# A change to a kernel

A Trainium2 kernel in raw Bass. Each change is traced through the code before it is run; then its result is given, and at the end why.

## The inputs

From the reference program:

~~~python
D_MODEL = 1024
BATCH = 1
SEQ = 1024
DEPTH = 1
SSD_HEADS = 8
SSD_HEAD_DIM = 64
SSD_INNER = SSD_HEADS * SSD_HEAD_DIM
SSD_GROUPS = 2
SSD_STATE = 128
SSD_CONV = 4
SSD_CHUNK = 128
SSD_XBC = SSD_INNER + 2 * SSD_GROUPS * SSD_STATE
DT_MIN = 0.001
DT_MAX = 0.1
MLA_HEADS = 8
MLA_NOPE = 64
MLA_ROPE = 32
MLA_QK = MLA_NOPE + MLA_ROPE
MLA_V = 64
MLA_Q_RANK = 256
MLA_KV_RANK = 128
MLA_INNER = MLA_HEADS * MLA_V
ROPE_THETA = 10000.0
ATTN_BLOCK = 128
MAX_POS_OFFSET = 4096
D_MIX = SSD_INNER + MLA_INNER
IN_SPLITS = (SSD_INNER, SSD_XBC, SSD_HEADS, MLA_Q_RANK, MLA_KV_RANK, MLA_ROPE)
D_IN_PROJ = sum(IN_SPLITS)
MOE_GROUPS = 4
MOE_EXPERTS_PER_GROUP = 8
MOE_EXPERTS = MOE_GROUPS * MOE_EXPERTS_PER_GROUP
MOE_TOP_K = 2
MOE_FF = 256
N_MOD = 6
EPS = 1e-6
kernel_name = "hymba_ssd_mla_hmoe_block"
~~~

The reference program's inputs, by name, type and shape:

~~~text
x: float32 [1, 1024, 1024]
c: float32 [1, 1024]
positions: int32 [1, 1024]
ada_w: float32 [1, 1024, 6144]
ada_b: float32 [1, 6144]
pre_norm_mix: float32 [1, 1024]
post_norm_mix: float32 [1, 1024]
pre_norm_ffn: float32 [1, 1024]
post_norm_ffn: float32 [1, 1024]
w_in: float32 [1, 1024, 1960]
conv_w: float32 [1, 4, 1024]
conv_b: float32 [1, 1024]
dt_bias: float32 [1, 8]
a_log: float32 [1, 8]
d_skip: float32 [1, 8]
ssd_norm: float32 [1, 512]
q_norm: float32 [1, 256]
w_uq: float32 [1, 256, 8, 96]
kv_norm: float32 [1, 128]
w_ukv: float32 [1, 128, 8, 128]
mla_out_norm: float32 [1, 512]
w_out: float32 [1, 1024, 1024]
w_group_router: float32 [1, 1024, 4]
b_group_router: float32 [1, 4]
w_expert_router: float32 [1, 1024, 32]
b_expert_router: float32 [1, 4, 8]
w_gate: float32 [1, 32, 1024, 256]
w_up: float32 [1, 32, 1024, 256]
w_down: float32 [1, 32, 256, 1024]
~~~

## The kernel

This version passes the check below. Parts that the changes do not touch are left out, as marked.

~~~python
import math
from contextlib import ExitStack
import numpy as np
import concourse.bass as bass
from concourse import mybir
F32 = mybir.dt.float32
BF16 = mybir.dt.bfloat16
I32 = mybir.dt.int32
ALU = mybir.AluOpType
ACT = mybir.ActivationFunctionType
AX_X = mybir.AxisListType.X
P = 128
# ... lines 13 to 18 left out
def hybrid_block(nc, x, c, positions, ada_w, ada_b, pre_norm_mix, post_norm_mix, pre_norm_ffn,
# ... lines 20 to 22 left out
    _, T, D = x.shape
    NT = T // P
    KC = D // P
    H = dt_bias.shape[1]
    TAPS, CH = conv_w.shape[1:]
    NCT = CH // P
    IN_SSD = ssd_norm.shape[1]
# ... lines 30 to 32 left out
    RQ, MH, QK = w_uq.shape[1:]
    RKV = w_ukv.shape[1]
# ... lines 35 to 37 left out
    ROPE = QK - NOPE
    HR = ROPE // 2
    QC = RQ // P
    REST = H + RQ + RKV + ROPE
    NG, EPG = b_expert_router.shape[1:]
# ... lines 43 to 46 left out
    HALF = 512
    NH2 = T // HALF
    SCALE = QK ** -0.5
    ctx = ExitStack()
    with ctx:
# ... lines 52 to 54 left out
        def keep(name, shape, dt=F32):
            n = int(np.prod(shape[1:])) * (2 if dt == BF16 else 4)
            t = nc.alloc_sbuf_tensor_at(name, shape, dt, offset=at[0])
            at[0] += (n + 31) // 32 * 32
            return t
        ident = keep("ident", [P, P])
        ones = keep("ones", [P, P])
# ... lines 62 to 67 left out
        G1 = keep("G1", [P, D])
        A2 = keep("A2", [P, D])
# ... lines 70 to 79 stand in the diff
        conv_col = keep("conv_col", [P, (TAPS + 1) * NCT])
        pos_i = keep("pos_i", [NT, P], I32)
        pos_f = keep("pos_f", [NT, P])
        pos_col = keep("pos_col", [P, NT])
# ... lines 84 to 90 left out
        assert at[0] - FRONT >= 4 * D
        dtb = keep("dtb", [P, H])
        a_row = keep("a_row", [P, H])
        dsk = keep("dsk", [P, H])
        qn_col = keep("qn_col", [P, QC])
        kvn_col = keep("kvn_col", [P, 1])
        minus_half = keep("minus_half", [P, NT])
# ... lines 98 to 104 stand in the diff
        row_inv = keep("row_inv", [P, 2, NT // 2, 2])
        HT = P // 2
# ... lines 107 to 117 left out
        def place(name, off, shape, dt=F32):
            return nc.alloc_sbuf_tensor_at(name, shape, dt, offset=REGION + off)
        W_IN_B = KC * w_in.shape[2] * 4
        R_A = 0
        R_HT = W_IN_B
        R_X = R_HT + KC * T * 4
        R_Z = R_X + (NCT * (T + PAD) * 4 + 31) // 32 * 32
        R_U = R_Z + NT * IN_SSD * 4
# ... lines 126 to 140 stand in the diff
        ada_row = place("ada_row", R_U, [1, 2 * D])
        uq_nope = place("uq_nope", R_S + 8192, [P, QC, MH, NOPE])
        uq_pe = place("uq_pe", R_S + 12288, [P, QC, MH, ROPE])
        uk_nope = place("uk_nope", R_S, [P, MH, NOPE])
        uv_w = place("uv_w", R_S + 2048, [P, MH, V])
# ... lines 146 to 189 left out
        before = front("before", 2176, [P, NT, E])
# ... lines 191 to 234 left out
        PS = ctx.enter_context(nc.psum_tensor("PS", [P, 8, HALF], F32))
        BANK = [PS[:, i, :] for i in range(8)]
        def on_pe(t):
            return sum(1 for v in PE_TILES if v < t)
        def pe_sum(t):
            n = PE_TILES.index(t) % 4 * 2
# ... lines 241 to 247 stand in the diff
            kpeT_done kpe_act kpe_dve kpe_copied pad_zeroed qpe_done qpeT_done qpe_act qpe_dve v_done v_read
            qk_done max_done exp_done pT_done pT_dve pT_act pv_done inv_done o_copied oT_done o_read dt_pos dt_exp a_exp adt_done cums_done cums_read cums_exp ssd_xT ssd_cb ssd_rows
# ... lines 250 to 263 stand in the diff
            kpeT_done kpe_act kpe_dve kpe_copied pad_zeroed qpe_done qpeT_done qpe_act qpe_dve v_done v_read w_up_loaded trig_done c_sq_done angle_done""".split()
        S.update({new: S[old] for new, old in zip(LATE, EARLY, strict=False)})
        assert len(LATE) <= len(EARLY)
        block_in = nc.Block()
        block = block_in.__enter__()
# ... lines 269 to 286 stand in the diff
        GROUPS = UNITS // (2 * QUAD)
        QPE = MH * ROPE
# ... lines 289 to 301 left out
        def _(sp):
            def load_ada(n):
                part, k = n // KC, n % KC
# ... lines 305 to 339 stand in the diff
                sp.dma_start(uq_pe[:, k, :, :], uq_v[:, k, :, NOPE:]).then_inc(S["w_up_loaded"], 16)
            sp.dma_start(uk_nope[:, :, :], w_ukv[0][:, :, 0:NOPE]).then_inc(S["w_up_loaded"], 16)
# ... lines 342 to 344 left out
            sp.dma_start(w_r[:, :, 0:NG], w_group_router[0].rearrange("(p k) n -> p k n", k=KC)).then_inc(S["w_r_loaded"], 16)
            sp.dma_start(w_r[:, :, NG:], w_expert_router[0].rearrange("(p k) n -> p k n", k=KC)).then_inc(S["w_r_loaded"], 16)
        pool_steps = [0]
        def inverse_root(pool, q, t, ready, value, n=1, done="rstd_done"):
            pool.wait_ge(ready, value)
            pool_steps[0] += 1
            pool.tensor_scalar(rstd[:, q:q + n, t], stat[:, q:q + n, t], EPS, None, ALU.add).then_inc(S["pool_step"], 1)
            pool.wait_ge(S["pool_step"], pool_steps[0])
# ... lines 353 to 355 left out
        def _(pool):
            def link(ins):
                pool_steps[0] += 1
                ins.then_inc(S["pool_step"], 1)
                pool.wait_ge(S["pool_step"], pool_steps[0])
# ... lines 361 to 383 left out
            for t_, v_ in ((G1, post_norm_mix), (A2, pre_norm_ffn), (G2, post_norm_ffn)):
                pool.dma_start(t_[:, :], rows(v_[0])).then_inc(S["rows_loaded"], 16)
# ... lines 386 to 395 left out
            pool.wait_ge(S["kpe_act"], NH2)
            pool.wait_ge(S["kpe_dve"], NH2)
# ... lines 398 to 418 left out
            pool.wait_ge(S["a_exp"], 1)
            link(pool.tensor_tensor(f(adt), f(dt_all), a_row[:, :].unsqueeze(1).to_broadcast([P, NT, H]), ALU.mult))
# ... lines 421 to 441 stand in the diff
                act.wait_ge(S[f"x_loaded{t}"], 16)
                if t:
                    act.wait_ge(S["sq_done"], t)
                act.activation(junk[:, :], x_in[t][:, :], ACT.Square, scale=D ** -0.5,
                               accum_out=stat[:, 0, t:t + 1]).then_inc(S["sq_done"], 1)
            def raw_half(t):
                act.wait_ge(S["xT_done"], t + 1)
                act.activation(hT[:, 0:KC // 2, t * P:(t + 1) * P], BANK[t % 2 * 2].rearrange("p (k n) -> p k n", n=P), ACT.Copy)\
                    .then_inc(S["hT_act"], 1)
            def hT_half(t):
                act.wait_ge(S["xT_done"], t + 1)
                for k in range(KC // 2):
                    last = act.activation(hT[:, k, t * P:(t + 1) * P], BANK[t % 2 * 2][:, k * P:(k + 1) * P],
                                          ACT.Identity, scale=A1[:, k:k + 1], bias=B1[:, k:k + 1])
                last.then_inc(S["hT_act"], 1)
            def unit_of(n):
                hh, ct = n // NCT, n % NCT
                act.wait_ge(S["unit_done"], n + 1)
                act.activation(xbc[:, ct, PAD + hh * HALF:PAD + (hh + 1) * HALF], BANK[4 + n % 4][:, :],
                               ACT.Copy).then_inc(S["unit_act"], 1)
            for t in range(FIRST):
                mean_square(t)
            for t in range(FIRST):
                raw_half(t)
            act.wait_ge(S["mod1_ready"], 1)
            act.wait_ge(S["hT_act"], FIRST)
            act.wait_ge(S["hT_dve"], FIRST)
# ... lines 469 to 474 stand in the diff
            hT_half(5)
            unit_of(0)
            hT_half(6)
            hT_half(7)
# ... lines 479 to 483 left out
            def latent_T(t):
                act.wait_ge(S["cT_done"], t + 1)
                cols, b = slice(t * P, (t + 1) * P), latent_bank(t)
                for k in range(QC):
                    act.activation(cT[:, k, cols], BANK[b][:, k * P:(k + 1) * P], ACT.Copy, scale=qn_col[:, k:k + 1])
                act.activation(cT[:, QC, cols], BANK[b][:, QC * P:RKC * P], ACT.Copy,
                               scale=kvn_col[:, :]).then_inc(S["cT_read"], 1)
            for t in range(NT):
# ... lines 492 to 494 left out
                act.activation(zs[:, t, :], BANK[t % 2][:, 0:IN_SSD], ACT.Silu).then_inc(S["z_read"], 1)
# ... lines 496 to 506 left out
            for hh in range(NH2):
                half = slice(hh * HALF, (hh + 1) * HALF)
# ... lines 509 to 534 left out
            act.activation(a_row[:, :], a_row[:, :], ACT.Exp).then_inc(S["a_exp"], 1)
            for st in range(UNITS + 1):
# ... lines 537 to 550 left out
                if st >= 1 and unit(st - 1)[1] >= QUAD:
# ... lines 552 to 555 left out
                    act.activation(probsT[g % 4][:, HALF:n], BANK[5][:, 0:n - HALF], ACT.Copy).then_inc(S["pT_act"], 1)
        step_dve = [0]
        @block.vector
        def _(dve):
            step = step_dve
            def mark(ins):
                step[0] += 1
                ins.then_inc(S["dve_step"], 1)
                return step[0]
            def link(ins):
                dve.wait_ge(S["dve_step"], mark(ins))
# ... lines 567 to 570 left out
            def raw_half(t):
                dve.wait_ge(S["xT_done"], t + 1)
                dve.tensor_copy(hT[:, KC // 2:, t * P:(t + 1) * P], BANK[t % 2 * 2 + 1].rearrange("p (k n) -> p k n", n=P))\
                    .then_inc(S["hT_dve"], 1)
            def ada_chunk(n):
                part, k = n // KC, n % KC
# ... lines 577 to 584 stand in the diff
                                                   ALU.mult, ALU.add)
                ins.then_inc(S["ada_step"], 1)
                if k < KC - 1:
                    dve.wait_ge(S["ada_step"], n + 1)
# ... lines 589 to 591 left out
            raw_half(1)
            normed(2)
# ... lines 594 to 619 stand in the diff
                    last = dve.tensor_scalar(hT[:, k, t * P:(t + 1) * P],
                                             BANK[t % 2 * 2 + 1][:, (k - KC // 2) * P:(k - KC // 2 + 1) * P],
                                             A1[:, k:k + 1], B1[:, k:k + 1], ALU.mult, ALU.add)
# ... lines 623 to 630 stand in the diff
            wide = [P, NT, HR]
            link(dve.tensor_tensor(ang[:, :, :], inv_freq[:, :].unsqueeze(1).to_broadcast(wide),
                                   pos_col[:, :].unsqueeze(2).to_broadcast(wide), ALU.mult))
# ... lines 634 to 642 left out
            def add_bias_row(part):
                dve.wait_ge(S["ada_step"], (part + 1) * KC)
                dve.wait_ge(S["ada_row_loaded"], 16 * part)
                dve.tensor_tensor(acc[0:1, :], acc[0:1, :], ada_row[0:1, :], ALU.add).then_inc(S["acc_ready"], 1)
            def mod_rows(part):
                dve.wait_ge(S["rows_loaded"], 48)
                first, second = ((G1, B2), (A2, G2))[part - 1]
# ... lines 650 to 656 stand in the diff
                        ins = dve.scalar_tensor_tensor(o, b, 1.0, o, ALU.add, ALU.mult)
# ... lines 658 to 665 stand in the diff
                hh, ct = n // NCT, n % NCT
                if n % 2:
                    dve.wait_ge(S["unit_done"], n + 1)
                    dve.tensor_copy(xbc[:, ct, PAD + hh * HALF:PAD + (hh + 1) * HALF], BANK[4 + n % 4][:, :])\
                        .then_inc(S["unit_dve"], 1)
                    for _ in range(2):
                        ada_chunk(done)
                        done += 1
                        if done % KC == 0:
                            add_bias_row(done // KC - 1)
# ... lines 676 to 682 stand in the diff
                    dve.wait_ge(S["conv_silu"], ct - 1)
                if ct == 0:
                    dve.wait_ge(S["unit_act"], NH2 * NCT // 2)
                w = lambda j: conv_col[:, j * NCT + ct:j * NCT + ct + 1]
                o = conv_tmp[ct % 2][:, :]
                link(dve.tensor_scalar(o, xbc[:, ct, PAD:], w(PAD), conv_col[:, TAPS * NCT + ct:TAPS * NCT + ct + 1],
# ... lines 689 to 694 left out
            def latent(t):
                dve.wait_ge(S["rstd_done"], NT + t + 1)
                cols = slice(t * P, (t + 1) * P)
# ... lines 698 to 701 left out
            for t in range(NT):
                dve.wait_ge(S["rest_done"], t + 1)
                dve.tensor_copy(dt_raw[:, t, :], BANK[6 + t % 2][:, 0:H])
                dve.tensor_copy(u2[:, t, :], BANK[6 + t % 2][:, H:REST]).then_inc(S["rest_read"], 1)
# ... lines 706 to 736 left out
            for hh in range(NH2):
                half = slice(hh * HALF, (hh + 1) * HALF)
                for p in range(PAIRS):
                    dve.wait_ge(S["kn_done"], hh * PAIRS + p + 1)
                    dve.tensor_copy(kT[2 * p + 1][nope_rows(1), half], BANK[2 + p][nope_rows(1), :]).then_inc(S["kn_dve"], 1)
# ... lines 742 to 754 left out
                if hh == NH2 - 1:
                    dve.wait_ge(S["fold_pe"], 1)
                    dve.tensor_copy(modc[:, :], BANK[4][:, 0:2 * KC]).then_inc(S["fold_dve"], 1)
# ... lines 758 to 763 left out
            for st in range(UNITS + 5):
# ... lines 765 to 769 left out
                if st == 0:
                    dve.wait_ge(S["fold_pe"], 2)
                    dve.wait_ge(S["fold_dve"], 1)
                    dve.tensor_tensor(rb_row[:, :], BANK[5][:, 0:NG + E], rb_row[:, :], ALU.add).then_inc(S["fold_dve"], 1)
# ... lines 774 to 796 left out
        def _(pe):
            pe.wait_ge(S["masks_made"], 1)
            def x_T(t):
                pe.wait_ge(S["xn_done"], t + 1)
                if t >= 2:
# ... lines 802 to 837 stand in the diff
                for q in range(4):
                    b = 2 + q % 2
                    if (part - 1) * 4 + q >= 2:
# ... lines 841 to 869 stand in the diff
                pe.wait_ge(S["cn_done"], t + 1)
                if t >= NT - 2:
                    pe.wait_ge(S["z_read"], NT)
                elif t >= 2:
                    pe.wait_ge(S["cT_read"], t - 1)
                for k in range(RKC):
                    last = pe.transpose(BANK[latent_bank(t)][:, k * P:(k + 1) * P], c_n[:, k, t * P:(t + 1) * P], ident[:, :])
                last.then_inc(S["cT_done"], 1)
            pe.wait_ge(S["win_rest_loaded"], 32)
# ... lines 879 to 886 stand in the diff
                    pe.wait_ge(S["rest_read"], t - 1)
                elif t == 0:
# ... lines 889 to 895 stand in the diff
                    mod_sum(2)
# ... lines 897 to 899 left out
            pe.wait_ge(S["mod_rows_ready"], 4 * (PARTS - 1))
# ... lines 901 to 919 left out
            def router_row():
                pe.wait_ge(S["v_read"], NT)
                pe.wait_ge(S["w_r_loaded"], 32)
# ... lines 923 to 973 left out
            pe.wait_ge(S["kpe_act"], NH2)
            pe.wait_ge(S["kpe_dve"], NH2)
# ... lines 976 to 982 left out
            for st in range(UNITS + 5):
                if st < UNITS:
# ... lines 985 to 992 left out
                    for c0 in range(0, (i + 1) * P, HALF):
                        c1 = min(c0 + HALF, (i + 1) * P)
# ... lines 995 to 1011 left out
                if 2 <= st <= UNITS + 1 and st % 2:
                    g = st - 2
                    p, i, _ = unit(g)
# ... lines 1015 to 1065 left out
        with nc.Block() as block:
            @block.sync
            def _(sp):
# ... lines 1069 to 1096 left out
                sp.wait_ge(S["lg_done"], NT)
# ... lines 1098 to 1133 left out
            def _(pool):
# ... lines 1135 to 1173 left out
                pool.wait_ge(S["idx_read"], 1)
# ... lines 1175 to 1199 left out
            def _(pe):
# ... lines 1201 to 1203 left out
                pe.matmul(BANK[7][:, 0:NH], ones[:, :], adt_f, start=True, stop=True).then_inc(S["cums_done"], 1)
# ... lines 1205 to 1256 left out
                def cat_T_of(t):
# ... lines 1258 to 1261 left out
                    if t >= 3:
                        pe.wait_ge(S["lg_read"], t - 2)
# ... lines 1264 to 1280 left out
                def h2_T_of(t):
# ... lines 1282 to 1284 left out
                    if t:
                        pe.wait_ge(S["lg_read"], t)
# ... lines 1287 to 1289 left out
                def route(t):
                    pe.wait_ge(S["h2T_act"], t + 1)
                    pe.wait_ge(S["h2T_dve"], t + 1)
                    for k in range(KC):
                        last = pe.matmul(BANK[4][:, 0:NG + E], h2_T[:, k, :], w_r[:, k, :], start=(k == 0), stop=(k == KC - 1))
                    last.then_inc(S["lg_done"], 1)
# ... lines 1296 to 1328 left out
                pe.wait_ge(S["rt_both"], NT - 1)
                pe.matmul(BANK[1][:, 0:(NT - 1) * E], tri_lt[:, :], both[:, 0:NT - 1, :].rearrange("p t e -> p (t e)"), start=True, stop=False)
                pe.matmul(BANK[1][:, 0:(NT - 1) * E], ones[:, :], before[:, 0:NT - 1, :].rearrange("p t e -> p (t e)"), start=False, stop=True)\
                    .then_inc(S["rank_early"], 1)
                h2_T_of(NT - 1)
                route(NT - 1)
                pe.wait_ge(S["rt_both"], NT)
# ... lines 1336 to 1338 left out
                pe.matmul(BANK[3][:, 0:E], ones[:, :], before[:, NT - 1, :], start=False, stop=True).then_inc(S["ranks_done"], 1)
                for j in range(2):
                    pe.wait_ge(S["slots_done"], j + 1)
# ... lines 1342 to 1345 left out
                last.then_inc(S["idx_done"], 1)
# ... lines 1347 to 1370 left out
                def hidden_T(n):
                    if n:
                        pe.wait_ge(S["th_read"], FC * n)
                    for k in range(FC):
                        pe.wait_ge(S["hid_done"], FC * n + k + 1)
                        pe.transpose(BANK[HID_BANK[k]][:, 0:P], hid[n % 2][:, k, :], ident[:, :]).then_inc(S["th_done"], 1)
# ... lines 1377 to 1422 left out
            def _(act):
# ... lines 1424 to 1454 left out
                def out_square(t):
# ... lines 1456 to 1459 left out
                    act.activation(junk[:, :], PS[:, 6:8, :].rearrange("p a n -> p (a n)"),
                                   ACT.Square, scale=D ** -0.5, accum_out=stat[:, 5, t:t + 1]).then_inc(S["yo_sq"], 1)
# ... lines 1462 to 1467 left out
                def h2T_half(t):
                    act.wait_ge(S["h2T_done"], t + 1)
                    if t:
                        act.wait_ge(S["lg_done"], t)
                    act.activation(h2_T[:, 0:KC // 2, :], BANK[4].rearrange("p (k n) -> p k n", n=P), ACT.Copy)\
                        .then_inc(S["h2T_act"], 1)
# ... lines 1474 to 1493 left out
                act.wait_ge(S["route_act"], 1)
                act.activation(g_ex[:, :, :], g_ex[:, :, :], ACT.Exp).then_inc(S["router_exp"], 1)
                act.wait_ge(S["route_act"], 2)
                act.activation(e2[:, :], e2[:, :], ACT.Exp).then_inc(S["router_exp"], 1)
# ... lines 1498 to 1510 left out
                def y_of(n):
# ... lines 1512 to 1515 left out
                    act.activation(y_e[b][:, 0:HALF], BANK[5], ACT.Copy).then_inc(S["ye_act"], 1)
# ... lines 1517 to 1525 left out
                def nearer_down(n, w):
                    if n:
                        act.wait_ge(S["dn_done"], n)
                    act.activation(near_dn[0][:, :], w[:, 2 * KC * FF + 0 * D:2 * KC * FF + 1 * D], ACT.Copy).then_inc(S["near_dn_act"], 1)
# ... lines 1530 to 1552 left out
                for t in range(NT):
                    if t + 1 < NT and t + 1 not in PE_TILES:
                        scaled(t + 1)
                    if t in PE_TILES:
                        act.wait_ge(S["ysum_pe"], PE_TILES.index(t) + 1)
# ... lines 1558 to 1564 left out
            def _(dve):
                def link(ins):
                    step_dve[0] += 1
                    ins.then_inc(S["dve_step"], 1)
                    dve.wait_ge(S["dve_step"], step_dve[0])
# ... lines 1570 to 1588 left out
                def cb_of(ch):
                    dve.wait_ge(S["ssd_b"], ch + 1)
                    dve.tensor_tensor(cb[ch % 2][:, :, :], BANK[1][:, G * P:2 * G * P].rearrange("p (g l) -> p g l", g=G),
                                      tri[:, :].unsqueeze(1).to_broadcast([P, G, P]), ALU.mult).then_inc(S["ssd_cbm"], 1)
# ... lines 1593 to 1761 left out
                        dve.tensor_scalar(rev[:, :], iota_row[:, 0:E], -1.0, 64.0, ALU.mult, ALU.add).then_inc(S["rev_made"], 1)
# ... lines 1763 to 1775 left out
                dve.tensor_tensor(g_ex[:, :, :], logits[:, :, 0:NG], wide(g_max, NG), ALU.subtract).then_inc(S["route_act"], 1)
                dve.tensor_tensor(e2[:, :], m2[:, :], m1[:, :], ALU.subtract).then_inc(S["route_act"], 1)
# ... lines 1778 to 1802 left out
                dve.tensor_scalar(idx_i[:, :], dst_i[:, :], 1, None, ALU.logical_shift_right).then_inc(S["idx_read"], 1)
# ... lines 1804 to 1900 left out
def kernel(**inputs):
# ... lines 1902 to 1911 left out
    shape = inputs["x"].shape
# ... lines 1913 to 1916 left out
~~~

## The check

Each version is built for the chip and then run in the instruction-level simulator with its race detector on. The run must end, and the outputs must be finite and agree with the reference within bounds. A version can fail by a data race, a semaphore race, a deadlock, NaN or inf, wrong values, a read of memory that it has not written, or a refusal by the build. The simulator fills memory that was never written with NaN and refuses most reads of bytes that still belong to an earlier tile. The race detector takes semaphore waits and drains, with what follows from them, as order. Queue order serves between TensorE's matmuls and transposes, except in the row-tile case below; on another engine it does not order a compute instruction's write after an earlier compute instruction's read, whatever the distance. It also counts as data races, when nothing orders them, two engines on one PSUM bank and 32-partition quadrant, reads included; two matmuls from different row tiles of one tiling mode into one bank and quadrant; and two Pool instructions in which different Q7 cores both read or both write the same 16 partitions, the cores being counted from each operand's start partition. A wait on an engine's compute instruction covers its earlier compute instructions. Most reads of SBUF or PSUM bytes last written under another tensor's name are refused, padding included.

## Change 1, to the kernel above

~~~diff
--- before.py
+++ after.py
@@ -70,10 +70,9 @@
         B2 = keep("B2", [P, D])
         G2 = keep("G2", [P, D])
         A1 = keep("A1", [P, KC])
-        B1 = keep("B1", [P, KC])
         c_col = keep("c_col", [P, KC])
         c_act = keep("c_act", [P, KC])
-        pre1_col = keep("pre1_col", [P, KC])
+        first_col = keep("first_col", [P, 3 * KC])
         cat_gain = keep("cat_gain", [P, KC])
         FRONT = at[0]
         conv_rows = keep("conv_rows", [(TAPS + 1) * NCT, P])
@@ -98,7 +97,6 @@
         stat = keep("stat", [P, 8, NT])
         rstd = keep("rstd", [P, 8, NT])
         modc = keep("modc", [P, 2 * KC])
-        b1_col = keep("b1_col", [P, 2, KC])
         rb_row = keep("rb_row", [P, NG + E])
         row_max = keep("row_max", [P, 2])
         row_sum = keep("row_sum", [P, 2, NT // 2, 2])
@@ -126,15 +124,20 @@
         LAT = REST - H
         R_S = R_U + NT * LAT * 4
         R_END = R_S + 24576
-        w_in_sb = place("w_in_sb", R_A, [P, KC, w_in.shape[2]])
+        w_x = place("w_x", R_A, [P, KC, CH])
+        w_z = place("w_z", R_A + KC * CH * 4, [P, KC, IN_SSD])
+        w_rest = place("w_rest", R_A + KC * (CH + IN_SSD) * 4, [P, KC, REST])
         hT = place("hT", R_HT, [P, KC, T])
         xbc = place("xbc", R_X, [P, NCT, T + PAD])
         zs = place("zs", R_Z, [P, NT, IN_SSD])
         u2 = place("u2", R_U, [P, NT, LAT])
         x_in = [place(f"x_in{i}", R_Z + 4096 * i if i < 7 else R_S + 16384, [P, D]) for i in range(NT)]
         acc = place("acc", R_S, [P, 2 * D])
-        mod_rows4 = place("mod_rows4", R_S, [P, HALF])
-        ada_first = [place(f"ada_first{i}", R_X + 8192 * i, [P, 2 * D]) for i in range(4)]
+        KH = KC // 2
+        mod_rows4 = [place(f"mod_rows4{h}", R_S + 1024 * h, [P, D // 4]) for h in range(2)]
+        first_rows = place("first_rows", R_S + 2048, [3 * KC, P])
+        FIRST_OFF = [R_X + 8192 * i for i in range(4)] + [R_A + KC * CH * 4 + 8192 * i for i in range(3)] + [R_S + 8192]
+        ada_first = [place(f"ada_first{i}", o, [P, 2, 2, D // 2]) for i, o in enumerate(FIRST_OFF)]
         ada_later = [place(f"ada_later{i}", R_S + 8192 * (i + 1), [P, 2 * D]) for i in range(2)]
         conv_tmp = [place(f"conv_tmp{i}", R_S + 16384 + 4096 * i, [P, T]) for i in range(2)]
         junk = place("junk", R_END, [P, D])
@@ -241,7 +244,8 @@
             return PS[:, n:n + 2, :].rearrange("p a n -> p (a n)")
         NAMES = """c_loaded small_loaded masks_made x_loaded0 x_loaded1 x_loaded2 x_loaded3 x_loaded4 x_loaded5 x_loaded6 x_loaded7
             win_x_loaded0 win_x_loaded1 win_x_loaded2 win_x_loaded3 win_rest_loaded ada_loaded0 ada_loaded1 hs_act hs_dve
-            ada_loaded2 ada_loaded3 ada_row_loaded rows_loaded c_ready ada_step acc_ready mod1_ready mod_rows_ready
+            first_loaded0 first_loaded1 first_loaded2 first_loaded3 first_loaded4 first_loaded5 first_loaded6 first_loaded7
+            first_copied first_turned first_small ada_row_loaded rows_loaded c_ready ada_step acc_ready mod1_ready mod_rows_ready
             mod_summed sq_done rstd_done xn_done xT_done hT_act hT_dve unit_done unit_act unit_dve z_done z_read
             rest_done rest_read conv_done conv_silu consts_T consts_read angle_done trig_done c_sq_done
             w_up_loaded kpe_step kpe_spread cn_done cT_done cT_read rope_step kn_done kn_act kn_dve qn_done qn_act qn_dve
@@ -250,14 +254,14 @@
             ssd_diag ssd_off ssd_state ssd_cbm ssd_arg ssd_xd ssd_xsk ssd_m ssd_y1 ssd_prev ssd_b ssd_exp
             ssd_xds ssd_prevd ssd_y ssd_offr fold_pe fold_dve w_out_loaded ssd_ysum y_sq_done cat_done catT_done catT_act catT_dve yo_done
             yo_sq y_out x_res_loaded0 x_res_loaded1 x2_done x2_sq h2_half h2_done h2_stored0 h2_stored1 h2T_done
-            h2T_act h2T_dve lg_done lg_read w_r_loaded router_exp rt_both ranks_done slots_done idx_done
-            idx_read route_act w_loaded0 w_loaded1 w_loaded2 w_loaded3 w_loaded4 w_loaded5 pool_step dve_step""".split()
+            h2T_act h2T_dve lg_done lg_read w_r_loaded rt_both w_loaded0 w_loaded1 w_loaded2 w_loaded3 w_loaded4 w_loaded5 pool_step dve_step""".split()
         S = {n: sem(n) for n in NAMES}
         LATE = """tx_done tx_act tx_dve gu_done silu_done hid_done th_done th_read dn_done ye_act ye_dve ye_stored0
             ye_stored1 w_ready w_here tx_half x2_stored0 x2_stored1 x2_back near_gu_act near_gu_dve near_dn_act near_dn_dve pair_step pairs_made xg_loaded0 xg_loaded1 ya_scaled ysum_done ysum_sq o_scaled o_done o_stored yg_loaded0 yg_loaded1 yg_loaded2
             yg_loaded3 yg_loaded4 yg_loaded5 yg_loaded6 yg_loaded7 moe_stored w_diag ysum_pe
-            rstd_y rstd_yo rstd_x2 rank_early rev_made""".split()
-        EARLY = """x_loaded0 x_loaded1 win_x_loaded0 win_rest_loaded ada_loaded0 ada_loaded1 ada_loaded2 ada_row_loaded
+            rstd_y rstd_yo rstd_x2 rank_early rev_made router_exp route_act ranks_done slots_done idx_done idx_read""".split()
+        EARLY = """x_loaded0 x_loaded1 win_x_loaded0 win_rest_loaded ada_loaded0 ada_loaded1 first_loaded2 ada_row_loaded
+            first_loaded0 first_loaded1 first_loaded3 first_loaded4 first_loaded5 first_loaded6 first_loaded7 first_copied first_turned
             c_ready ada_step acc_ready mod1_ready mod_rows_ready mod_summed sq_done xn_done xT_done hT_act
             hT_dve unit_done unit_act unit_dve z_done z_read rest_done rest_read conv_done conv_silu consts_T
             consts_read kpe_step kpe_spread cn_done cT_done cT_read rope_step kn_done kn_act kn_dve qn_done qn_act qn_dve
@@ -269,18 +273,19 @@
         ROW0 = 2 * D
         PARTS = ada_w.shape[2] // ROW0
         ada_v = ada_w[0].rearrange("(p k) n -> p k n", k=KC)
-        win_v = w_in[0].rearrange("(p k) n -> p k n", k=KC)
+        first_v = ada_w[0][:, 0:ROW0].rearrange("(p k) (s h f) -> p k s h f", k=KC, s=2, h=2)
+        win_v = w_in[0].rearrange("(k p) n -> p k n", p=P)
         XC0, XC1 = IN_SSD, IN_SSD + CH
         col = lambda v: v[0].rearrange("(p k) -> p k", k=v.shape[1] // P)
         rows = lambda v, n=P: v.partition_broadcast(n)
         def ada_place(n):
-            if n < KC:
-                return ada_first[n % 4], n % 4, n // 4 + 1
-            return ada_later[n % 2], n % 2, KC // 4 + (n - KC) // 2 + 1
-        SMALL = 14
+            return ada_later[n % 2], n % 2, (n - KC) // 2 + 1
+        SMALL = 12
         FIRST = HALF // P
-        SCALE_ACT = (1, 3, 5)
-        SCALE_DVE = tuple(k for k in range(KC) if k not in SCALE_ACT)
+        SCALE_ACT = (1,)
+        SCALE_DVE = [tuple(k for k in range(h * KH, (h + 1) * KH) if k not in SCALE_ACT) for h in range(2)]
+        BY_DVE = SCALE_DVE[0] + SCALE_DVE[1]
+        B1 = modc
         PAIRS = MH // 2
         UNITS = PAIRS * NT * 2
         QUAD = NT // 2
@@ -305,35 +310,41 @@
                 buf, i, _ = ada_place(n)
                 if n >= KC + 2:
                     sp.wait_ge(S["ada_step"], n - 1)
-                elif 4 <= n < KC:
-                    sp.wait_ge(S["ada_step"], n - 3)
                 sp.dma_start(buf[:, :], ada_v[:, k, part * ROW0:(part + 1) * ROW0]).then_inc(S[f"ada_loaded{i}"], 16)
             def load_x(t):
                 sp.dma_start(x_in[t][:, :], x[0, t * P:(t + 1) * P, :]).then_inc(S[f"x_loaded{t}"], 16)
+            def load_first(h, i):
+                n = 4 * h + i
+                for s_ in range(2):
+                    sp.dma_start(ada_first[n][:, :, s_, :], first_v[:, 2 * i:2 * i + 2, s_, h, :]).then_inc(S[f"first_loaded{n}"], 16)
             def load_win_x(i):
-                c0, c1 = XC0 + i * CH // 4, XC0 + (i + 1) * CH // 4
-                sp.dma_start(w_in_sb[:, :, c0:c1], win_v[:, :, c0:c1]).then_inc(S[f"win_x_loaded{i}"], 16)
+                c0, c1 = i * CH // 4, (i + 1) * CH // 4
+                sp.dma_start(w_x[:, :, c0:c1], win_v[:, :, XC0 + c0:XC0 + c1]).then_inc(S[f"win_x_loaded{i}"], 16)
             sp.dma_start(c_col[:, :], col(c)).then_inc(S["c_loaded"], 16)
             for t in range(FIRST):
                 load_x(t)
-            for n in range(KC):
-                load_ada(n)
+            for i in range(4):
+                load_first(0, i)
             load_win_x(0)
+            load_win_x(1)
+            for i in range(4):
+                load_first(1, i)
             for t in range(FIRST, NT):
                 load_x(t)
-            for i in range(1, 4):
+            for i in range(2, 4):
                 load_win_x(i)
-            sp.dma_start(w_in_sb[:, :, 0:XC0], win_v[:, :, 0:XC0]).then_inc(S["win_rest_loaded"], 16)
-            sp.dma_start(w_in_sb[:, :, XC1:], win_v[:, :, XC1:]).then_inc(S["win_rest_loaded"], 16)
+            sp.wait_ge(S["ada_step"], KC)
+            sp.dma_start(w_z[:, :, :], win_v[:, :, 0:XC0]).then_inc(S["win_rest_loaded"], 16)
+            sp.dma_start(w_rest[:, :, :], win_v[:, :, XC1:]).then_inc(S["win_rest_loaded"], 16)
             sp.wait_ge(S["xT_done"], NT)
             for n in range(KC, PARTS * KC):
                 if n % KC == 0:
                     if n // KC == 2:
-                        sp.wait_ge(S["acc_ready"], 2)
+                        sp.wait_ge(S["acc_ready"], 1)
                     sp.dma_start(ada_row[0:1, :], ada_b[0:1, n // KC * ROW0:(n // KC + 1) * ROW0])\
                         .then_inc(S["ada_row_loaded"], 16)
                 load_ada(n)
-            sp.wait_ge(S["mod_summed"], 4 * (PARTS - 1) + 1)
+            sp.wait_ge(S["mod_summed"], 4 * (PARTS - 1))
             uq_v = w_uq[0].rearrange("(p k) h d -> p k h d", k=QC)
             for k in range(QC):
                 sp.dma_start(uq_nope[:, k, :, :], uq_v[:, k, :, 0:NOPE]).then_inc(S["w_up_loaded"], 16)
@@ -421,21 +432,8 @@
             pool.tensor_scalar(f(adt), f(adt), -1.0, None, ALU.mult).then_inc(S["adt_done"], 1)
         @block.scalar
         def _(act):
-            act.dma_start(pre1_col[:, :], col(pre_norm_mix)).then_inc(S["small_loaded"], 16)
-            half = P // 2
-            act.dma_start(cat_gain[0:half, :], ssd_norm[0].rearrange("(p k) -> p k", k=KC)).then_inc(S["small_loaded"], 16)
-            act.dma_start(cat_gain[half:P, :], mla_out_norm[0].rearrange("(p k) -> p k", k=KC)).then_inc(S["small_loaded"], 16)
-            act.dma_start(conv_rows[0:TAPS * NCT, :], conv_w[0].rearrange("j (n p) -> (j n) p", p=P)).then_inc(S["small_loaded"], 16)
-            act.dma_start(conv_rows[TAPS * NCT:, :], conv_b[0].rearrange("(n p) -> n p", p=P)).then_inc(S["small_loaded"], 16)
-            act.dma_start(pos_i[:, :], positions[0].rearrange("(n p) -> n p", p=P)).then_inc(S["small_loaded"], 16)
-            act.dma_start(dtb[:, :], rows(dt_bias[0])).then_inc(S["small_loaded"], 16)
-            act.dma_start(a_row[:, :], rows(a_log[0])).then_inc(S["small_loaded"], 16)
-            act.dma_start(dsk[:, :], rows(d_skip[0])).then_inc(S["small_loaded"], 16)
-            act.dma_start(qn_col[:, :], col(q_norm)).then_inc(S["small_loaded"], 16)
-            act.dma_start(kvn_col[:, :], col(kv_norm)).then_inc(S["small_loaded"], 16)
-            act.dma_start(b1_col[:, :, :], ada_b[0, 0:ROW0].rearrange("(s p k) -> p s k", s=2, k=KC)).then_inc(S["small_loaded"], 16)
-            act.dma_start(rb_row[:, 0:NG], rows(b_group_router[0])).then_inc(S["small_loaded"], 16)
-            act.dma_start(rb_row[:, NG:], rows(b_expert_router[0].rearrange("g e -> (g e)"))).then_inc(S["small_loaded"], 16)
+            act.dma_start(first_rows[0:2 * KC, :], ada_b[0, 0:ROW0].rearrange("(n p) -> n p", p=P)).then_inc(S["first_small"], 16)
+            act.dma_start(first_rows[2 * KC:, :], pre_norm_mix[0].rearrange("(n p) -> n p", p=P)).then_inc(S["first_small"], 16)
             act.wait_ge(S["c_loaded"], 16)
             act.activation(c_act[:, :], c_col[:, :], ACT.Silu).then_inc(S["c_ready"], 1)
             def mean_square(t):
@@ -469,6 +467,19 @@
             for k in SCALE_ACT:
                 act.activation(hT[:, k, 0:HALF], hT[:, k, 0:HALF], ACT.Identity, scale=A1[:, k:k + 1], bias=B1[:, k:k + 1])\
                     .then_inc(S["hs_act"], 1)
+            half = P // 2
+            act.dma_start(cat_gain[0:half, :], ssd_norm[0].rearrange("(p k) -> p k", k=KC)).then_inc(S["small_loaded"], 16)
+            act.dma_start(cat_gain[half:P, :], mla_out_norm[0].rearrange("(p k) -> p k", k=KC)).then_inc(S["small_loaded"], 16)
+            act.dma_start(conv_rows[0:TAPS * NCT, :], conv_w[0].rearrange("j (n p) -> (j n) p", p=P)).then_inc(S["small_loaded"], 16)
+            act.dma_start(conv_rows[TAPS * NCT:, :], conv_b[0].rearrange("(n p) -> n p", p=P)).then_inc(S["small_loaded"], 16)
+            act.dma_start(pos_i[:, :], positions[0].rearrange("(n p) -> n p", p=P)).then_inc(S["small_loaded"], 16)
+            act.dma_start(dtb[:, :], rows(dt_bias[0])).then_inc(S["small_loaded"], 16)
+            act.dma_start(a_row[:, :], rows(a_log[0])).then_inc(S["small_loaded"], 16)
+            act.dma_start(dsk[:, :], rows(d_skip[0])).then_inc(S["small_loaded"], 16)
+            act.dma_start(qn_col[:, :], col(q_norm)).then_inc(S["small_loaded"], 16)
+            act.dma_start(kvn_col[:, :], col(kv_norm)).then_inc(S["small_loaded"], 16)
+            act.dma_start(rb_row[:, 0:NG], rows(b_group_router[0])).then_inc(S["small_loaded"], 16)
+            act.dma_start(rb_row[:, NG:], rows(b_expert_router[0].rearrange("g e -> (g e)"))).then_inc(S["small_loaded"], 16)
             for t in range(FIRST, NT):
                 mean_square(t)
             hT_half(4)
@@ -577,8 +588,8 @@
                 buf, i, loads = ada_place(n)
                 dve.wait_ge(S[f"ada_loaded{i}"], 16 * loads)
                 if k == 0:
-                    if part:
-                        dve.wait_ge(S["mod_summed"], 4 * part - 3)
+                    if part > 1:
+                        dve.wait_ge(S["mod_summed"], 4 * (part - 1))
                     ins = dve.tensor_scalar(acc[:, :], buf[:, :], c_act[:, 0:1], None, ALU.mult)
                 else:
                     ins = dve.scalar_tensor_tensor(acc[:, :], buf[:, :], c_act[:, k:k + 1], acc[:, :],
@@ -594,26 +605,31 @@
             normed(3)
             raw_half(2)
             raw_half(3)
+            dve.wait_ge(S["first_turned"], 1)
+            dve.tensor_copy(first_col[:, :], BANK[7][:, 0:3 * KC]).then_inc(S["consts_T"], 1)
+            dve.wait_ge(S["consts_T"], 1)
+            dve.wait_ge(S["hT_act"], FIRST)
+            dve.wait_ge(S["hT_dve"], FIRST)
+            def first_scaled(h):
+                dve.wait_ge(S["ada_step"], KH * (h + 1))
+                dve.tensor_copy(mod_rows4[h][:, :], BANK[4 * (1 - h)][:, 0:D // 4]).then_inc(S["first_copied"], 1)
+                halves = lambda v: v.rearrange("p (s h q b) -> p s h q b", s=2, h=2, q=2)[:, :, h, :, :]
+                ks = slice(h * KH, (h + 1) * KH)
+                dve.wait_ge(S["first_turned"], h + 2)
+                link(dve.tensor_tensor(halves(modc[:, :]),
+                                       BANK[5 - 4 * h][:, 0:2 * P].rearrange("p (b s q j) -> p s q b j", b=2, s=2, q=2)[:, :, :, :, 0],
+                                       halves(first_col[:, 0:2 * KC]), ALU.add))
+                dve.scalar_tensor_tensor(A1[:, ks], modc[:, KC + h * KH:KC + (h + 1) * KH], 1.0,
+                                         first_col[:, 2 * KC + h * KH:2 * KC + (h + 1) * KH], ALU.add, ALU.mult)\
+                    .then_inc(S["mod1_ready"], 1)
+                dve.wait_ge(S["mod1_ready"], h + 1)
+                for k in SCALE_DVE[h]:
+                    dve.tensor_scalar(hT[:, k, 0:HALF], hT[:, k, 0:HALF], A1[:, k:k + 1], B1[:, k:k + 1], ALU.mult, ALU.add)\
+                        .then_inc(S["hs_dve"], 1)
+            first_scaled(0)
+            first_scaled(1)
             dve.wait_ge(S["small_loaded"], 16 * SMALL)
             dve.tensor_copy(pos_f[:, :], pos_i[:, :]).then_inc(S["consts_T"], 1)
-            dve.wait_ge(S["ada_step"], KC)
-            dve.tensor_copy(mod_rows4[:, :], BANK[4]).then_inc(S["acc_ready"], 1)
-            dve.wait_ge(S["mod_summed"], 1)
-            link(dve.tensor_tensor(modc[:, :].rearrange("p (r k) -> p r k", k=KC // 2),
-                                   BANK[5].rearrange("p (k r j) -> p r k j", k=KC // 2, r=4)[:, :, :, 0],
-                                   b1_col[:, :, :].rearrange("p s (g k) -> p (s g) k", g=2), ALU.add))
-            dve.tensor_copy(B1[:, :], modc[:, 0:KC])
-            dve.scalar_tensor_tensor(A1[:, :], modc[:, KC:2 * KC], 1.0, pre1_col[:, :], ALU.add, ALU.mult)\
-                .then_inc(S["mod1_ready"], 1)
-            dve.wait_ge(S["mod1_ready"], 1)
-            dve.wait_ge(S["hT_act"], FIRST)
-            dve.wait_ge(S["hT_dve"], FIRST)
-            for k in SCALE_DVE:
-                dve.tensor_scalar(hT[:, k, 0:HALF], hT[:, k, 0:HALF], A1[:, k:k + 1], B1[:, k:k + 1], ALU.mult, ALU.add)\
-                    .then_inc(S["hs_dve"], 1)
-            dve.wait_ge(S["consts_T"], 2)
-            dve.tensor_copy(conv_col[:, :], BANK[7][:, 0:(TAPS + 1) * NCT])
-            dve.tensor_copy(pos_col[:, :], BANK[7][:, P:P + NT]).then_inc(S["consts_read"], 1)
             def hT_half(t):
                 dve.wait_ge(S["xT_done"], t + 1)
                 for k in range(KC // 2, KC):
@@ -623,8 +639,11 @@
                 last.then_inc(S["hT_dve"], 1)
             for t in range(FIRST, NT):
                 normed(t)
-            hT_half(4)
-            hT_half(5)
+            for t in range(FIRST, NT):
+                hT_half(t)
+            dve.wait_ge(S["consts_T"], 3)
+            dve.tensor_copy(conv_col[:, :], BANK[0][:, 0:(TAPS + 1) * NCT])
+            dve.tensor_copy(pos_col[:, :], BANK[0][:, P:P + NT]).then_inc(S["consts_read"], 1)
             dve.wait_ge(S["consts_read"], 1)
             turn1, turn2 = 6.28125, float(np.float32(int((2 * math.pi - 6.28125) * 2 ** 20) / 2 ** 20))
             turn3 = 2 * math.pi - turn1 - turn2
@@ -650,7 +669,7 @@
                 for q in range(4):
                     b = BANK[2 + q % 2]
                     o = (first if q < 2 else second)[:, q % 2 * HALF:(q % 2 + 1) * HALF]
-                    dve.wait_ge(S["mod_summed"], 4 * part - 3 + q + 1)
+                    dve.wait_ge(S["mod_summed"], 4 * (part - 1) + q + 1)
                     if part == 1 and q >= 2:
                         ins = dve.tensor_copy(o, b)
                     elif part == 2 and q < 2:
@@ -658,8 +677,6 @@
                     else:
                         ins = dve.tensor_tensor(o, b, o, ALU.mult)
                     ins.then_inc(S["mod_rows_ready"], 1)
-            hT_half(6)
-            hT_half(7)
             dve.memset(xbc[:, :, 0:PAD], 0.0)
             done = KC
             for n in range(NH2 * NCT):
@@ -676,7 +693,7 @@
                 if n == NCT:
                     mod_rows(1)
             dve.wait_ge(S["small_loaded"], 16 * SMALL)
-            dve.wait_ge(S["acc_ready"], PARTS)
+            dve.wait_ge(S["acc_ready"], PARTS - 1)
             assert NCT == NT
             def conv(ct):
                 if ct >= 2:
@@ -802,36 +819,42 @@
                     pe.wait_ge(S["hT_act"], t - 1)
                     pe.wait_ge(S["hT_dve"], t - 1)
                 for k in range(KC):
-                    last = pe.transpose(BANK[t % 2 * 2 + k // 4][:, k % 4 * P:(k % 4 + 1) * P], x_in[t][:, k::KC], ident[:, :])
+                    last = pe.transpose(BANK[t % 2 * 2 + k // 4][:, k % 4 * P:(k % 4 + 1) * P], x_in[t][:, k * P:(k + 1) * P], ident[:, :])
                 last.then_inc(S["xT_done"], 1)
-            def first_mod(k):
-                if k == 0:
+            def first_mod(h, i):
+                if h + i == 0:
                     pe.wait_ge(S["c_ready"], 1)
-                buf, i, loads = ada_place(k)
-                pe.wait_ge(S[f"ada_loaded{i}"], 16 * loads)
-                for r in range(4):
-                    cols = buf[:, r // 2 * D:(r // 2 + 1) * D].rearrange("c (p k) -> c k p", k=KC)[:, r % 2 * (KC // 2):(r % 2 + 1) * (KC // 2), :]
-                    last = pe.matmul(BANK[4][32 * r:32 * (r + 1), :], c_act[:, k:k + 1].to_broadcast([P, 32]), cols,
-                                     start=(k == 0), stop=(k == KC - 1))
+                pe.wait_ge(S[f"first_loaded{4 * h + i}"], 32)
+                for k in range(2):
+                    for r in range(4):
+                        last = pe.matmul(BANK[4 * (1 - h)][32 * r:32 * (r + 1), 0:D // 4],
+                                         c_act[:, 2 * i + k:2 * i + k + 1].to_broadcast([P, 32]),
+                                         ada_first[4 * h + i][:, k, r // 2, r % 2 * (D // 4):(r % 2 + 1) * (D // 4)],
+                                         start=(i + k == 0), stop=(i == KH - 1 and k == 1))
                 last.then_inc(S["ada_step"], 1)
+            def first_turn(h):
+                pe.wait_ge(S["first_copied"], h + 1)
+                for k in range(2):
+                    last = pe.transpose(BANK[5 - 4 * h][:, k * P:(k + 1) * P], mod_rows4[h][:, k * P:(k + 1) * P], ident[:, :])
+                last.then_inc(S["first_turned"], 1)
+            def warm(n):
+                for _ in range(n):
+                    pe.matmul(BANK[6][:, 0:P], ident[:, :], ones[:, :], start=True, stop=True)
             x_T(0)
             x_T(1)
-            first_mod(0)
+            first_mod(0, 0)
             x_T(2)
-            first_mod(1)
             x_T(3)
-            for k in range(2, KC):
-                first_mod(k)
-            pe.wait_ge(S["consts_T"], 1)
-            n = (TAPS + 1) * NCT
-            pe.transpose(BANK[7][:, 0:n], conv_rows[:, :], ident[0:n, 0:n])
-            pe.transpose(BANK[7][:, P:P + NT], pos_f[:, :], ident[0:NT, 0:NT]).then_inc(S["consts_T"], 1)
-            pe.wait_ge(S["acc_ready"], 1)
-            for k in range(KC // 2):
-                last = pe.transpose(BANK[5][:, k * P:(k + 1) * P], mod_rows4[:, k * P:(k + 1) * P], ident[:, :])
-            last.then_inc(S["mod_summed"], 1)
+            pe.wait_ge(S["first_small"], 32)
+            pe.transpose(BANK[7][:, 0:3 * KC], first_rows[:, :], ident[0:3 * KC, 0:3 * KC]).then_inc(S["first_turned"], 1)
+            for i in range(1, KH):
+                warm(4)
+                first_mod(0, i)
+            warm(2)
+            first_turn(0)
+            warm(5)
             def mod_sum(part):
-                pe.wait_ge(S["acc_ready"], part + 1)
+                pe.wait_ge(S["acc_ready"], part)
                 if part == 1:
                     pe.wait_ge(S["hT_act"], NT)
                     pe.wait_ge(S["hT_dve"], NT)
@@ -841,29 +864,48 @@
                         pe.wait_ge(S["mod_rows_ready"], (part - 1) * 4 + q - 1)
                     last = pe.matmul(BANK[b][:, :], ones[:, :], acc[:, q * HALF:(q + 1) * HALF], start=True, stop=True)
                     last.then_inc(S["mod_summed"], 1)
-            for n in range(NH2 * NCT):
+            def unit_part(n, k0, k1):
                 hh, ct = n // NCT, n % NCT
-                if n == 3:
-                    pe.wait_ge(S["consts_read"], 1)
-                if n < NCT and ct % 2 == 0:
+                if n < NCT and ct % 2 == 0 and k0 == 0:
                     pe.wait_ge(S[f"win_x_loaded{ct // 2}"], 16)
-                if n == NCT:
-                    pe.wait_ge(S["hT_act"], NT)
-                    pe.wait_ge(S["hT_dve"], NT)
-                if n >= 4:
-                    pe.wait_ge(S["unit_dve"] if n % 2 else S["unit_act"], n // 2 - 1)
-                for k in range(KC):
+                for k in range(k0, k1):
                     if n == 0:
                         if k in SCALE_ACT:
                             pe.wait_ge(S["hs_act"], SCALE_ACT.index(k) + 1)
                         else:
-                            pe.wait_ge(S["hs_dve"], SCALE_DVE.index(k) + 1)
-                    last = pe.matmul(BANK[4 + n % 4][:, :], w_in_sb[:, k, XC0 + ct * P:XC0 + (ct + 1) * P],
+                            pe.wait_ge(S["hs_dve"], BY_DVE.index(k) + 1)
+                    last = pe.matmul(BANK[4 + n % 4][:, :], w_x[:, k, ct * P:(ct + 1) * P],
                                      hT[:, k, hh * HALF:(hh + 1) * HALF], start=(k == 0), stop=(k == KC - 1))
-                last.then_inc(S["unit_done"], 1)
+                if k1 == KC:
+                    last.then_inc(S["unit_done"], 1)
+            unit_part(0, 0, KH)
+            unit_part(1, 0, KH)
+            first_mod(1, 0)
+            first_mod(1, 1)
+            unit_part(2, 0, KH)
+            first_mod(1, 2)
+            first_mod(1, 3)
+            unit_part(3, 0, KH // 2)
+            first_turn(1)
+            unit_part(3, KH // 2, KH)
+            for n in range(4):
+                unit_part(n, KH, KC)
                 if n < 2:
                     x_T(FIRST + 2 * n)
                     x_T(FIRST + 2 * n + 1)
+            for n in range(4, NH2 * NCT):
+                if n == 6:
+                    pe.wait_ge(S["hT_act"], NT - 1)
+                    pe.wait_ge(S["hT_dve"], NT - 1)
+                    pe.wait_ge(S["consts_T"], 2)
+                    m = (TAPS + 1) * NCT
+                    pe.transpose(BANK[0][:, 0:m], conv_rows[:, :], ident[0:m, 0:m])
+                    pe.transpose(BANK[0][:, P:P + NT], pos_f[:, :], ident[0:NT, 0:NT]).then_inc(S["consts_T"], 1)
+                if n == NCT:
+                    pe.wait_ge(S["hT_act"], NT)
+                    pe.wait_ge(S["hT_dve"], NT)
+                pe.wait_ge(S["unit_dve"] if n % 2 else S["unit_act"], n // 2 - 1)
+                unit_part(n, 0, KC)
                 if n == NCT:
                     mod_sum(1)
             def latent_T(t):
@@ -879,8 +921,10 @@
             for t in range(NT):
                 if t >= 2:
                     pe.wait_ge(S["z_read"], t - 1)
+                elif t == 0:
+                    pe.wait_ge(S["consts_read"], 1)
                 for k in range(KC):
-                    last = pe.matmul(BANK[t % 2][:, 0:IN_SSD], hT[:, k, t * P:(t + 1) * P], w_in_sb[:, k, 0:IN_SSD],
+                    last = pe.matmul(BANK[t % 2][:, 0:IN_SSD], hT[:, k, t * P:(t + 1) * P], w_z[:, k, :],
                                      start=(k == 0), stop=(k == KC - 1))
                 last.then_inc(S["z_done"], 1)
                 if t >= 2:
@@ -889,7 +933,7 @@
                     pe.wait_ge(S["unit_act"], NCT)
                     pe.wait_ge(S["unit_dve"], NCT)
                 for k in range(KC):
-                    last = pe.matmul(BANK[6 + t % 2][:, 0:REST], hT[:, k, t * P:(t + 1) * P], w_in_sb[:, k, XC1:],
+                    last = pe.matmul(BANK[6 + t % 2][:, 0:REST], hT[:, k, t * P:(t + 1) * P], w_rest[:, k, :],
                                      start=(k == 0), stop=(k == KC - 1))
                 last.then_inc(S["rest_done"], 1)
                 if t == 0:
~~~

### Trace

1. The diff, hunk by hunk.
 - `B1`, `pre1_col` and `b1_col` go; `first_col` [P, 24] comes.
 - `w_in_sb` splits into `w_x`, `w_z`, `w_rest`; `mod_rows4` becomes two tiles; `first_rows` is new; `ada_first` becomes eight tiles.
 - Semaphores `first_loaded0..7`, `first_copied`, `first_turned`, `first_small` are added; the LATE/EARLY aliases move.
 - `win_v` becomes (k p); `SMALL` 12; `SCALE_ACT` (1,); `B1 = modc`.
 - SP load order changes, with a wait on `ada_step` KC before `w_z`.
 - ACT issues two first DMAs early and twelve small ones later.
 - DVE: `first_scaled(h)`, all `hT_half` calls early, then a wait on `consts_T` 3.
 - PE: `first_mod(h, i)`, `first_turn`, `warm`, `unit_part`, and the constants' transposes inside the unit loop at n == 6. `mod_sum` counts shift by one.

2. Space and overlays. W_IN_B = 8·1960·4 = 62720. `w_x` is 0..32768, `w_z` 32768..49152, `w_rest` 49152..62720, which ends exactly at R_HT. `ada_first4..6` cover 32768..57344. Does the `w_z` load overwrite them while PE reads? SP waits `ada_step` 8, the eighth `first_mod`, and TensorE matmuls complete in order by the Trainium skill's TensorE page. `ada_first7` and `ada_later0` share R_S+8192, and the same wait covers them. `ada_later1` shares with `x_in7` behind `xT_done` 8. Closed.

3. Feature layout. `x_T` now transposes columns k·P..(k+1)·P, so hT[p, k] is feature k·128+p, and `win_v` uses (k p). Does `modc` match? Row block r = 2s+q of the first_mod bank holds s = r//2, columns q·256+b·128+p of half h. After the transpose the column is b·128+s·64+q·32+j; the view (b s q j) at j = 0 gives [p, s, q, b], and `halves` gives modc index s·8+h·4+q·2+b. `first_rows` rows 0..15 are ada_b blocks s·8+k, and rows 16..23 are the norm. The values agree.

4. Accumulation flags. `start=(i + k == 0)` once per half, over four 32-column groups in four quadrants of one bank. The skill's PSUM page puts the zero region at bank × quadrant, so the groups do not clear each other. Half 0 uses bank 4, half 1 bank 0, and the open unit groups banks 4, 5, 6, 7. Bank 4's DVE read precedes `hs_dve` 1, for which unit 0 waits. Bank 0 was read by ACT, and DVE waits `hT_act` 4 before `hs_dve`. Banks 5 and 7 are read before `hs_dve` 1 as well. Banks 0 and 1 are reused by `x_T(4)` after `hs_dve` 7. Closed.

5. Counts. `first_turned` goes 1 (constants), 2, 3; DVE waits 1, then h+2 = 2, 3. `first_loadedN` gets two DMAs, 32, and PE waits 32. `hs_dve` reaches 7 with BY_DVE = (0,2,3,4,5,6,7); k = 4 waits 4. `mod1_ready` 1 suffices for ACT, since it reads only columns 0..3 of A1 and B1, all of half 0. `acc_ready` is now 1, 2 and `mod_sum(part)` waits part. `mod_summed` is 4 per part, and chunk 16 waits 4 before it rewrites acc. The twelve small DMAs match `SMALL`.

6. acc at R_S overlays `mod_rows4` and `first_rows`. DVE has waited `first_turned` 3 before chunk 8, so PE's reads are over. Closed.

7. `warm` reads `ones` under PE's initial `masks_made` wait. The lines making `ones` are left out, so nothing is concluded.

8. Constants' order. `consts_T` rises: DVE's `first_col` copy gives 1, `pos_f` gives 2, and PE's `pos_f` transpose gives 3. Before the change the waits used a total of 2 from one DVE and one PE increment, so the unprinted lines add none. DVE now runs at block level: `first_scaled` twice, `pos_f`, `normed(4..7)`, `hT_half(4..7)`, then `dve.wait_ge(S["consts_T"], 3)`. Can PE reach the third increment without later DVE work?

9. PE by hand. After half 1, `unit_part(n, KH, KC)` for n = 0..3 with x_T(4..7) between. These need `hT_act` and `hT_dve` up to 6; ACT's four `raw_half` calls, `hT_half(4)` and `hT_half(5)`, and DVE's halves supply them. Then `for n in range(4, NH2 * NCT)`:
 - n = 4: waits `unit_act` ≥ 4//2−1 = 1. `unit_of(0)` gives it. Passes.
 - n = 5: odd, waits `unit_dve` ≥ 5//2−1 = 1.
 - n = 6: the constants' transposes would run here and raise `consts_T` to 3.

10. Who raises `unit_dve` to 1? Only `dve.tensor_copy(xbc[...], BANK[4 + n % 4][:, :]).then_inc(S["unit_dve"], 1)` in DVE's unit loop at n = 1. That loop follows `dve.memset(xbc[:, :, 0:PAD], 0.0)`, which comes after the `consts_T` 3 wait, the `consts_read` wait and the angle work. DVE therefore waits for `consts_T` 3, which PE issues at n = 6, while PE at n = 5 waits for `unit_dve` 1, which DVE issues after that wait. The old code placed the transposes before the unit loop, outside any `unit_dve` wait. Its `consts_read` wait at n == 3 also came before the first unit wait.

11. Could another engine break the cycle? ACT increments `unit_act` only; SP and Pool have no printed increment of either semaphore. The in-order streams of PE and DVE fix the cycle on every schedule.

12. Weighing. The overlays, layouts, flags and counts traced above hold up to unit 4. The cycle between PE at unit 5 and DVE at `consts_T` 3 is certain and comes before any output. The forecast is a deadlock.

Verdict before the run: it deadlocks (chance of passing: 3 in 100).

### Result

The version deadlocked.

~~~text
DeadlockException: Deadlock detected!
simulate(): machine quiescent with 70 timeline(s) still parked — deadlock:
  core 0 I-1156: parked on SemWait { wait: SyncWait { sync_type: semaphore, id: 154, ant_name: Some("consts_T"), wait_mode: sem_ge_imm, wait_value: Some(3), wait_reg: None }, receive_overhead_ns: 7 }
  core 0 I-2141: parked on SemWait { wait: SyncWait { sync_type: semaphore, id: 147, ant_name: Some("unit_dve"), wait_mode: sem_ge_imm, wait_value: Some(1), wait_reg: None }, receive_overhead_ns: 29 }
[cut]
~~~

## Trying a fix

Steps 9 and 10 found it. I-1156, parked on `consts_T` 3, is DVE's wait before its unit loop; I-2141, on `unit_dve` 1, is PE's at n = 5. The transposes must precede that wait; at n == 5 their block stands above it.

~~~diff
--- before.py
+++ after.py
@@ -895,5 +895,5 @@
                     x_T(FIRST + 2 * n + 1)
             for n in range(4, NH2 * NCT):
-                if n == 6:
+                if n == 5:
                     pe.wait_ge(S["hT_act"], NT - 1)
                     pe.wait_ge(S["hT_dve"], NT - 1)
~~~

Unit 4 needs only `unit_of(0)`; the block then needs `hT_act` 7, `hT_dve` 7 and `consts_T` 2, none of which depends on `unit_dve`. PE raises `consts_T` to 3 before it waits, so DVE can reach unit 1. Bank 0 is free once tile 6 has been read, and tile 7 uses banks 2 and 3. The remaining risk is a fault after unit 5 that the deadlock hid, in the shifted counts or the moved aliases; the printed lines show none. Chance of passing: 86 in 100.

The patched version passed the check.

The pass confirms that the patch cures the cycle; no second fault showed in the simulator, and the patched version was not run on a chip. Unit 4 needs more than `unit_of(0)`: it also waits for `win_x_loaded2`, whose load SP issues before any wait of its own, so that wait does not depend on `unit_dve` either. PE now waits for `hT_act` 7, `hT_dve` 7 and `consts_T` 2 one unit earlier, so unit 5 can no longer go ahead of the transposes. Moving DVE's constants and angle work behind its unit loop was not tried, and whether it would serve rests on left-out lines.

## Why change 1 failed

By the code's own order, a wait cannot be met by an increment that its engine's partner issues only after a wait on this engine's later work. Before the change, the transposes stood ahead of PE's whole unit loop, so no unit wait could hold them back.

A chip would hang too (not run): the Trainium skill's page on debugging hangs lists unsatisfiable semaphore waits as a cause.

The trace in hindsight. The forecast was right. Step 10 decided it, resting on step 9's count for unit 5. Step 7 rested on left-out lines for `ones` and concluded nothing. Step 11's claim about other engines rests on printed lines, and the two parked waits bear it out. The result settles step 8's question whether PE could reach the third increment without later DVE work: it could not. The trace named no second fault, and the patched version's pass showed none.

To carry over. When a producer is moved later in its own engine's stream, list every wait that it now stands behind, and check that none needs, directly or through another engine, an increment issued after the consumer's own wait for that producer.
